# A change to a kernel

A Trainium2 kernel in raw Bass. Each change is traced through the code before it is run; then its result is given, and at the end why.

## The inputs

From the reference program:

~~~python
D_MODEL = 1024
BATCH = 1
SEQ = 512
DEPTH = 2
HEAD_DIM = 64
N_Q_HEADS = 8
N_KV_HEADS = 2
ATTN_WIDTH = N_Q_HEADS * HEAD_DIM
KV_WIDTH = N_KV_HEADS * HEAD_DIM
LRU_HEADS = 4
LRU_WIDTH = LRU_HEADS * HEAD_DIM
CONV_GROUPS = 4
CONV_WIDTH = CONV_GROUPS * HEAD_DIM
MIX_WIDTH = ATTN_WIDTH + LRU_WIDTH + CONV_WIDTH
IN_SPLITS = (ATTN_WIDTH, KV_WIDTH, KV_WIDTH, LRU_WIDTH, LRU_WIDTH, CONV_WIDTH, CONV_WIDTH, CONV_WIDTH)
IN_PROJ_WIDTH = sum(IN_SPLITS)
WINDOW = 128
BLOCK = 128
LRU_CONV_K = 4
SHORT_CONV_K = 3
LRU_C = 8.0
D_FF = ((8 * D_MODEL // 3 + 127) // 128) * 128
N_SUBLAYERS = 3
N_MOD = 3 * N_SUBLAYERS
EPS = 1e-6
NEG_INF = -1e30
GRID_W = 64
CTX_LEN = 256
N_MIXERS = 4
QBLOCK = 128
ROPE_BASE = 10000.0
LN_EPS = 1e-5
RMS_EPS = 1e-6
NEG_INF_2 = -1e30
DEEPNORM_ALPHA = (2.0 * DEPTH) ** 0.25
DEEPNORM_BETA = (8.0 * DEPTH) ** -0.25
MLA_HEADS = 16
MLA_NOPE_DIM = 64
MLA_ROPE_DIM = 32
MLA_V_DIM = 64
MLA_Q_LORA = 384
MLA_KV_LORA = 256
NA_HEADS = 16
NA_ROWS = 8
def setup_inputs(seed=0):
    out = dict(first_inputs(seed))
    for name, value in second_inputs(seed + 1).items():
        if name != "x":
            out[name + "_2"] = value
    return out
def setup_inputs(seed=0):
    import zlib
    import numpy as np
    out = dict(_drawn_inputs(seed))
    spreads = {}
    factors = {'attn_sinks': 2.971,
     'lru_gate_a_b': 8.0,
     'lru_gate_x_b': 8.0,
     'g_final': 2.831,
     'ctx_2': 5.454,
     'ada_b_2': 8.0,
     'ffn_conv_b_2': 37.583,
     'mla_q_norm_2': 8.0,
     'mla_kv_norm_2': 8.0,
     'mla_w_qb_2': 4.497,
     'na_rpb_2': 64.0}
    for name, (base, spread) in spreads.items():
        noise = np.random.default_rng([zlib.crc32(name.encode()), seed]).standard_normal(out[name].shape)
        drawn = base * np.exp(spread * noise) if base else spread * noise
        out[name] = jnp.asarray(drawn.astype(out[name].dtype))
    for name, factor in factors.items():
        out[name] = (out[name] * factor).astype(out[name].dtype)
    return out
~~~

## The kernel

This version passes the check below. Parts that the changes do not touch are left out, as marked.

~~~python
import numpy as np
import concourse.bass as bass
from concourse import mybir
F32 = mybir.dt.float32
F32R = mybir.dt.float32r
ACT = mybir.ActivationFunctionType
ALU = mybir.AluOpType
AX_X = mybir.AxisListType.X
ds = bass.ds
P = 128
D = 1024
S = 512
C = 256
KD = D // P
# ... lines 15 to 25 left out
NQ, HD = 8, 64
# ... lines 27 to 37 left out
LQ, LKV, NOPE, ROPE = 384, 256, 64, 32
DQ = NOPE + ROPE
# ... lines 40 to 53 left out
        self.eng, self.sem, self.n = eng, sem, 0
# ... lines 55 to 106 left out
    return dict(kind="gu", iters=n // 2, shapes=[(KD, 2 * P)] * 2, n=n, wait_h=norm_first, gemv=gemv, lanes=lanes, conv=conv, k0=k0, N=N, ctx=ctx,
                dma=lambda i, j: [(None, wp[:, :, ds((j if conv is None else 1 - j) * FF + k0 * P + (i * 2 if j else i) * (P if j else 2 * P), 2 * P)])],
                totals=dict(g_read=n // 2, product=n // 2, hid_hi=n // 2, hid_lo=n // 2,
                            g_affine=n // 2 if conv is not None else 0, g_conv=n // 2 if conv is not None else 0,
                            u_affine=n // 2 if conv is not None else 0,
                            **(dict(u_first=1, u_first_affine=1, first_product=1, first_hi=1, first_lo=1) if conv is not None else {})))
SUMS = {None: {}, "ln": {}, "square": dict(squared=KD, square_summed=1), "mean": dict(mean_summed=1)}
HT = S // 2
# ... lines 115 to 117 left out
    return dict(squared=KD - n, pre_summed=1)
# ... lines 119 to 123 left out
    return dict(kind="dn", iters=KD // 2, shapes=[(nk, P)] * 2, nk=nk, gate=gate, gemv=gemv, lanes=lanes, N=N, ctx=ctx, sums=sums, turns_rows=turns_rows, ctx_in=ctx_in,
                dma=lambda i, j: [(None, wp[:, k0:k0 + nk, ds(j * P + i * (2 * P), P)])],
                totals=dict(down0=KD // 2, down1=KD // 2, **(squares_before_tail(1) if sums == "square" else SUMS[sums]),
                            **(dict(hc_tr=KD // 2, hc_in=KD // 2) if turns_rows else {}), **(dict(h_full=KD, h_hi=KD, h_ready=KD) if ctx_in else {})))
def proj_step(dma, gate, ctx_gate=None, sums=None, order=tuple(range(KD))):
    return dict(kind="proj", iters=2, shapes=[(KD, 2 * P)] * 2, gate=gate, ctx_gate=ctx_gate, sums=sums, order=order, N=S, ctx=False,
                dma=dma, totals=dict(proj0=2, proj1=2, **(squares_before_tail(2) if sums == "square" else SUMS[sums])))
# ... lines 131 to 134 left out
def plan_block2(a, col, last_dn):
    steps = []
    for l in range(DEPTH):
# ... lines 138 to 142 left out
        ln = lambda n, p: col[f"ln{n}_{p}"] + l * KD
# ... lines 144 to 175 left out
    return dict(kind="mla_in", iters=1, shapes=[(KD, hi - lo) for lo, hi in spans] + [(KD, P)],
                dma=dma,
                totals=dict(low_out=4, low_sq=5, low_sum=2, low_dev=2, low_made=2, low_spread=2, low_full=5, low_hi=5, low_lo=5,
                            pe_rot=1, pe_key=1, rope_in=48))
def mla_step(a):
# ... lines 181 to 183 left out
    def dma(i, j):
        w, per, first, second = ((wq, DQ, NOPE, ROPE), (wkv, P, NOPE, HD))[j]
# ... lines 186 to 190 left out
    return dict(kind="mla", iters=n, shapes=[(3, PER * DQ), (2, PER * P)], dma=dma,
                totals=dict(fill_made=11 * n, fill_out=11 * n, q_rot=n,
                            s_made=pairs * n, s_max=units * n, s_exp=units * n, s_shared=units * n,
                            turned0=units * n, turned1=units * n, copied0=units * n, copied1=units * n,
                            s_weighted=pairs * n, s_kept=PER * n, h_hi=KD - 1, h_ready=KD - 1))
# ... lines 196 to 203 left out
        kind, n = NA_PANELS[j]
# ... lines 205 to 208 left out
    return dict(kind="na", iters=1, shapes=[(KD, 2 * P)] * len(NA_PANELS), dma=dma,
                totals=dict(fill_made=na_made(32), fill_out=33, bias_in0=PER // 2 * n * 16 * ROWS, bias_in1=PER // 2 * n * 16 * ROWS,
                            bias_made=2 * NA_ALL, na_mask=16, band_in=n * 16 * 4 * ROWS, s_biased=NA_ALL,
                            s_made=NA_ALL, s_max=NA_ALL, s_exp=NA_ALL, turned0=NA_ALL, turned1=NA_ALL,
                            copied0=NA_ALL, copied1=NA_ALL, s_weighted=NA_ALL, s_shared=NA_ALL, s_kept=KD, h_hi=KD, h_ready=NA_POOL, na_low=KD - NA_POOL))
# ... lines 214 to 237 left out
    kind, n = part[0], part[1]
# ... lines 239 to 246 left out
        tot.update(deviation=1)
    if mode == "ln_x":
        tot.update(centred=KD)
# ... lines 250 to 254 left out
        tot.update(x_new=KD)
    if mode in ("rms_h", "mod_h") or then:
        tot.update(h_full=KD, h_hi=KD, h_ready=KD)
    return dict(kind="norm", mode=mode, A=A, B=B, N=N, ctx=ctx, dst=dst, then=then, fused=fused, totals=tot)
def rms_step(then, tail, mods, g=None):
# ... lines 260 to 262 left out
        tot.update(half_used=1, half_added=1, squared=2 * n, square_summed=2)
    if g is not None:
        tot.update(x_new=KD)
    return dict(kind="rms", then=then, tail=tail, mods=mods, g=g, totals=tot)
# ... lines 267 to 270 left out
        tot.update(half_used=2)
    return dict(kind="ln", tail=tail, A=A, B=B, then=then, totals=tot)
def end_step(tail, g, b):
    return dict(kind="end", tail=tail, affine=(g, b),
                totals=dict(half_used=1, half_added=1, row_tr=8, row_copied=8, mean_made=2, row_squared=4, deviation=2, o_out=4, affine_in=32))
def mods_step(need, lo, hi, plus=(), half=()):
    return dict(kind="mods", need=need, spans=[(lo, hi, lo)] if isinstance(lo, int) else lo, plus=plus, half=half, totals={})
# ... lines 278 to 285 left out
        before = steps[-1] if l else None
# ... lines 287 to 308 left out
MIX_ORDER = (4, 5, 0, 1, 2, 6, 7, 3)
# ... lines 310 to 323 left out
    return dict(kind="mixer", iters=1, shapes=[(KD, 2 * P)] * 8, dma=dma, l=l, w=a["w_in"][l],
                totals=dict(in_evac=13, mix_fill=5, lconv=2, gates_mm=2, gates_r=2, gates_i=2, lru_t=1, lru_m=1, lru_q=1, lru_a=1, lru_s=1, v_turned=1, v_in=1,
                            gelu=1, y_lru=1, y_sc=1, lam_in=1, lam_exp=1, at_s_read=8, at_s=8, at_max=8, at_exp=8, at_p=8, at_t0=8, at_t1=8, at_pt0=8, at_pt1=8,
                            at_o=8, y_at=4, h_hi=8, h_ready=MIX_POOL, mix_low=KD - MIX_POOL, misc_in=160))
# ... lines 328 to 336 left out
def build(nc, a, out):
# ... lines 338 to 345 left out
    PLAN = plan_block1(a, col)
    PLAN = PLAN + plan_block2(a, col, PLAN[-1])
    ctx_panels = []
    n_panels, n_gemvs, group_first, raw_count, raw_user = 0, 0, [], [0] * 4, [None] * 4
    for st in PLAN:
# ... lines 351 to 355 left out
        if st.get("ctx") and st["kind"] in ("gu", "dn"):
            st["raw_at"] = {}
            for i in range(st["iters"]):
                for j in range(2):
                    panel = n_panels + 2 * i + j
# ... lines 361 to 385 left out
    for before, st in zip(streams, streams[1:]):
        st["cols_before"] = before["kind"] == "gu" and before["conv"] is not None
    for st, following in zip(streams, streams[1:] + [None]):
        st["following"] = following
    for before, st in zip(PLAN, PLAN[1:]):
        st["pre"] = before if before["kind"] in ("rms", "ln") else None
    totals = Counts()
    for st in PLAN:
# ... lines 394 to 396 left out
    base = (nc.sbuf_base + 63) // 64 * 64
# ... lines 398 to 409 left out
    h_hi = sb("h_hi", [P, KD * S], F32R)
# ... lines 411 to 423 left out
    squares = sb("squares", [P, 8, S], at=tmp)
# ... lines 425 to 431 left out
    mean_m = sb("mean_m", [P, P])
    eps = sb("eps", [P, 2])
# ... lines 434 to 518 left out
    half_nt = lambda n, h: prob_nt[:, n % 2, :, :, h * HD:(h + 1) * HD].rearrange("p g t q -> p (g t) q")
# ... lines 520 to 523 left out
    ps_all = nc.alloc_psum_tensor("ps_all", [P, 8, S], F32)
    ps_g, ps_u, ps_d = ps_all[:, 0:2, :], ps_all[:, 2:4, :], ps_all[:, 4:6, :]
    scaled = ps_all[:, 2:4, 0:HT]
    stats = ps_all[:, 7, :], ps_all[:, 5, :]
    dev_col, r_col, gs_col, ga_col = rstd[:, 0:4], rstd[:, 4:8], rstd[:, 8:8 + KD], rstd[:, 8 + KD:8 + 2 * KD]
    row_sums = rstd[:, 36:40]
# ... lines 530 to 536 stand in the diff
    low_stats = ps_s, ps_mod
    low_spread = (ps_g[:, 1, :], ps_s[:, 0:C]), (ps_u[:, 1, :], ps_mod[:, 0:C])
    low_dev, low_r = ([stat[:, 32 + 16 * m + 8 * n:32 + 16 * m + 8 * n + T // P] for n in range(2)] for m in range(2))
# ... lines 540 to 547 stand in the diff
        return (g + i, 0) if isinstance(i, int) else (g, i)
    def mixed(k):
        return mq[:, k, :] if k < 4 else lt[:, k - 4, :] if k < 6 else sxt[:, k - 6, :]
    def mix_rows(k, s=slice(0, S)):
# ... lines 552 to 554 left out
    def proj_rows(st, k, s=slice(0, S)):
        if st["order"] is MIX_ORDER:
            return mix_rows(k, s)
        return [t[:, k * S:(k + 1) * S][:, s] for t in ((h_hi, h_lo) if st["ctx_gate"] is None else (lat_hi, lat_lo))]
# ... lines 559 to 567 left out
        bank = (5, 4)[h] if t["kind"] == "dn" else (2, 4)[h] + k - (KD - 2)
# ... lines 569 to 574 left out
    def ahead(st, i, j, last):
        per = len(st["shapes"])
        if j + 2 < per:
            return st, i, j + 2
        if not last:
            return st, i + 1, j + 2 - per
        f = st["following"]
        return (f, 0, j + 2 - per) if f is not None else None
# ... lines 583 to 610 left out
    def _(sp):
        def load_panel(st, i, j):
# ... lines 613 to 616 left out
            elif in_parts(st):
                sp.wait_ge(sem["w_split_lo"], st["raw_at"][i, j][2] + 1)
            elif isinstance(i, int) and i == 0 and j < 2:
                if st["p0"]:
                    sp.wait_ge(sem["w_split_lo"], st["raw_before"][j] + 1)
            else:
                sp.wait_ge(sem["w_split_lo"], number(st, i, j) - 1)
# ... lines 624 to 656 left out
        for st in PLAN:
# ... lines 658 to 687 left out
                sp.wait_ge(sem["h_ready"], b["h_ready"])
# ... lines 689 to 714 left out
                sp.wait_ge(sem["h_ready"], b["h_ready"])
# ... lines 716 to 769 left out
    def _(pool):
        pool.memset(mean_m[:, :], 1.0 / D).then_inc(sem["consts"], 1)
        pool.memset(eps[:, 0:1], EPS_RMS).then_inc(sem["consts"], 1)
        pool.memset(eps[:, 1:2], EPS_LN).then_inc(sem["consts"], 1)
        pool.memset(gate_w[:, :, :, :], 0.0).then_inc(sem["consts"], 1)
        pool.memset(table[:, :, :], 0.0).then_inc(sem["table_zero"], 1)
        def split_lo(target):
# ... lines 777 to 779 left out
            if in_parts(st):
                pool.wait_ge(sem["w_part_hi"], number(st, i, j) + 1 - ctx_first)
                nc.gpsimd.tensor_tensor(part_view(w_lo, st, j, 0), raw_part(st, i, j, 0), part_view(w_hi, st, j, 0).bitcast(F32), ALU.subtract).then_inc(sem["w_part_lo"], 1)
                pool.wait_ge(sem["w_split_hi"], number(st, i, j) + 1)
                nc.gpsimd.tensor_tensor(part_view(w_lo, st, j, 1), raw_part(st, i, j, 1), part_view(w_hi, st, j, 1).bitcast(F32), ALU.subtract).then_inc(sem["w_split_lo"], 1)
                return
# ... lines 786 to 795 stand in the diff
            pool.wait_ge(sem["h_hi"], b["h_hi"] + n + 1)
            nc.gpsimd.tensor_tensor(lo[:, k * N:(k + 1) * N], full, hi[:, k * N:(k + 1) * N].bitcast(F32),
                                    ALU.subtract).then_inc(sem["h_ready"], 1)
        split_lo((streams[0], 0, 0))
        split_lo((streams[0], 0, 1))
        for st in PLAN:
# ... lines 802 to 811 left out
                    pool.wait_ge(sem["h_hi"], b["h_hi"] + n + 1)
# ... lines 813 to 828 left out
            elif st["kind"] == "na":
                def made(u):
                    i, m = u // NA_N, u % NA_N
                    pair, j = m // 4, m % 4
                    if j == 0:
                        pool.wait_ge(sem[f"bias_in{pair}"], b[f"bias_in{pair}"] + (i + 1) * (2 * 16 * ROWS))
# ... lines 835 to 872 left out
    def rms_act(st, b, act, split_hi_part):
        tail = st["tail"]
        def square(h):
# ... lines 876 to 880 left out
            for k in tail_of(tail):
                nc.scalar.activation(squares.rearrange("p k n -> p (k n)")[:, half(k, h)], x[:, half(k, h)], ACT.Square).then_inc(sem["squared"], 1)
        def deviation(h):
            act.wait_ge(sem["square_summed"], b["square_summed"] + h + 1)
            nc.scalar.activation(dev_col[:, 2 * h:2 * h + 2], stats[h][:, 0:2], ACT.Sqrt, bias=eps[:, 0:1]).then_inc(sem["deviation"], 1)
        def high(n):
# ... lines 887 to 889 left out
            nc.scalar.activation(h_hi[:, half(k, h)], scaled[:, n % 2, :], ACT.Identity, bias=modc[:, c0:c0 + 1]).then_inc(sem["h_hi"], 1)
# ... lines 891 to 896 left out
        for n in range(2 * KD):
# ... lines 898 to 900 left out
            if tail and n == 2:
                deviation(1)
            if n in (3, 6):
                split_hi_part(follow, n // 6)
    def ln_act(st, b, act, split_hi):
        tail = st["tail"]
        square_of = squares.rearrange("p k n -> p (k n)")
        def square(n):
            h, k = n // KD, n % KD
            act.wait_ge(sem["centred"], b["centred"] + n + 1)
# ... lines 911 to 917 stand in the diff
            nc.scalar.activation(h_hi[:, half(k, h)], scaled[:, n % 2, :], ACT.Identity, bias=lbs_col[:, k:k + 1]).then_inc(sem["h_hi"], 1)
        def keep(h):
            nc.scalar.activation(r_sb[:, h * HT:(h + 1) * HT], ln_stats[h][:, 0:HT], ACT.Copy).then_inc(sem["r_kept"], 1)
        nc.scalar.activation(rstd[:, 32:33], eps[:, 0:1], ACT.Sqrt)
# ... lines 922 to 939 stand in the diff
        def copied(f, t):
            act.wait_ge(sem["row_tr"], b["row_tr"] + 4 * f + t + 1)
            nc.scalar.activation(x_turned[:, t, f * S:(f + 1) * S], ps_all[:, ROW_BANKS[t], :], ACT.Identity, accum_out=sum_col[:, 4 * f + t:4 * f + t + 1]).then_inc(sem["row_copied"], 1)
        def square(t):
            act.wait_ge(sem["row_copied"], b["row_copied"] + 4 + t + 1)
            act.wait_ge(sem["mean_made"], b["mean_made"] + t // 2 + 1)
            nc.scalar.activation(squares[:, 2 * (t % 2):2 * (t % 2) + 2, :].rearrange("p a b -> p (a b)"), x_turned[:, t, :], ACT.Square,
                                 bias=mean_col[:, t:t + 1], accum_out=var_col[:, t:t + 1]).then_inc(sem["row_squared"], 1)
        def deviation(h):
            act.wait_ge(sem["row_squared"], b["row_squared"] + 2 * h + 2)
            nc.scalar.activation(dev_col[:, 2 * h:2 * h + 2], var_col[:, 2 * h:2 * h + 2], ACT.Sqrt, bias=eps[:, 1:2], scale=1.0 / D).then_inc(sem["deviation"], 1)
        nc.scalar.activation(rstd[:, 32:33], eps[:, 0:1], ACT.Sqrt)
# ... lines 952 to 963 left out
    def mixer_act(st, b, act, split_hi):
        l = st["l"]
        dest = dict(lx=lx[:, :, :], q0=mq[:, 0:2, :], q1=mq[:, 2:4, :], sc=sct, sx=sxt, sb=sbt, lg=lg)
        def evac(j):
            act.wait_ge(sem["panel_used"], st["p0"] + j + 1)
            pair = (ps_g, ps_u)[j % 2]
            if MIX_PANELS[j] == "kv":
                nc.scalar.activation(mk[:, :], pair[:, 0, :], ACT.Copy)
                nc.scalar.activation(vt[:, :], pair[:, 1, :], ACT.Copy).then_inc(sem["in_evac"], 1)
            else:
                nc.scalar.activation(dest[MIX_PANELS[j]], pair[:, :, :], ACT.Copy).then_inc(sem["in_evac"], 1)
# ... lines 975 to 985 left out
        def gate(m, to, bias, done):
            for c in range(2):
                act.wait_ge(sem["gates_mm"], b["gates_mm"] + m + 1)
                nc.scalar.activation(to[:, c, :], ps_all[:, GATE_BANKS[m][c], :], ACT.Sigmoid, bias=bc(bias, c)).then_inc(sem[done], 1)
# ... lines 990 to 999 left out
        def first_copy(h):
# ... lines 1001 to 1003 left out
            nc.scalar.activation(att_t[:, h % 2, :, 0:HD], ps_d[:, 0, :].rearrange("p (t q) -> p t q", q=HD), ACT.Copy).then_inc(sem["at_pt0"], 1)
# ... lines 1005 to 1059 left out
    def mla_in_act(st, b, act, split_hi):
# ... lines 1061 to 1069 left out
        def deviation(n):
# ... lines 1071 to 1106 left out
    def mla_act(st, b, act, split_hi):
# ... lines 1108 to 1135 left out
        def exps(u, g):
# ... lines 1137 to 1143 left out
            pair = ps_all[:, 2 * g:2 * g + 2, :].rearrange("p b n -> p (b n)")
            W = C if ctx else T
            nc.scalar.activation(prob[n % 2][:, g, 0:W], pair[:, C:C + W], ACT.Exp,
                                 bias=stat[:, at + 1:at + 2], accum_out=stat[:, at + 2:at + 3]).then_inc(sem["s_exp"], 1)
# ... lines 1148 to 1257 left out
    def _(act):
# ... lines 1259 to 1272 left out
        def split_hi(target):
            if target is None:
                return
            st, i, j = target
            if in_parts(st):
                split_first(target)
                split_second(target)
                return
            act.wait_ge(sem[f"raw_in{j % 2}"], raw_need(st, i, j))
            if not (st["p0"] == 0 and isinstance(i, int) and i == 0 and j < 2):
                act.wait_ge(sem["panel_used"], number(st, i, j) - 1)
            nc.scalar.activation(w_view(w_hi, j % 2, st["shapes"][j]), raw_view(st, i, j),
                                 ACT.Copy).then_inc(sem["w_split_hi"], 1)
# ... lines 1286 to 1315 left out
        for st in PLAN:
# ... lines 1317 to 1368 left out
            elif st["kind"] == "gu":
# ... lines 1370 to 1382 left out
                def one(i, last):
# ... lines 1384 to 1396 left out
                    else:
# ... lines 1398 to 1407 left out
                        if last:
                            affine = lambda c: nc.scalar.activation(prod_t[:, c, 0:N], ps_u[:, c, 0:N], ACT.Identity,
                                                                    scale=colv[:, wc + 2 * FC + st["k0"] + c + i * 2:wc + 2 * FC + st["k0"] + c + i * 2 + 1],
                                                                    bias=colv[:, bc + st["k0"] + c + i * 2:bc + st["k0"] + c + i * 2 + 1])
# ... lines 1412 to 1642 left out
    def mla_pe(st, b, pe, triple):
# ... lines 1644 to 1691 left out
        def scores(u):
# ... lines 1693 to 1704 left out
            first, second = (lambda g: ps_all[:, 2 * g, C:2 * C]), (lambda g: ps_all[:, 2 * g + 1, :])
# ... lines 1706 to 1763 left out
        for u in range(U):
# ... lines 1765 to 1779 left out
            for c, k in LAT_FILLS.get(u, ()):
                pe.wait_ge(sem["fill_out"], b["fill_out"] + outs_upto(PASSES - 1, "k_odd"))
                pe.wait_ge(sem["w_split_lo"], st["following"]["p0"] + 1)
# ... lines 1783 to 1788 left out
    def na_pe(st, b, pe, triple, sum_squares):
        p0 = st["p0"]
        def fill(f, bank):
            parts = na_parts(f)
            if parts is None:
# ... lines 1794 to 1806 stand in the diff
                        ins = triple(ps, whi[:, k, P:2 * P], wlo[:, k, P:2 * P], *x_in, first, last)
                    elif part[0] == "kc":
                        ins = triple(half_ps, whi[:, k, P:2 * P], wlo[:, k, P:2 * P], *c_in, first, last)
                    else:
                        t = part[2]
                        tok = [u[:, t * P:(t + 1) * P] for u in c_in] if t < 2 else [u[:, (t - 2) * P:(t - 1) * P] for u in x_in]
                        ins = triple(half_ps, *tok, whi[:, k, :], wlo[:, k, :], first, last)
                if na_ends(part):
# ... lines 1815 to 1817 left out
        def scores(u):
            i, n = u // NA_N, u % NA_N
            pair, j = n // 4, n % 4
# ... lines 1821 to 1848 left out
        def weigh(u):
            i, n = u // NA_N, u % NA_N
            pair, j = n // 4, n % 4
# ... lines 1852 to 1863 left out
        for f, bank in enumerate(NA_BANKS):
# ... lines 1865 to 1867 left out
            if f == 0:
                ln = st["before"]
                pe.wait_ge(sem["centred"], ln["base"]["centred"] + KD)
# ... lines 1871 to 1873 left out
        for u in range(NA_ALL):
# ... lines 1875 to 1879 left out
            for c, k in NA_PROJ.get(u, ()):
                pe.wait_ge(sem["fill_out"], b["fill_out"] + 33)
                pe.wait_ge(sem["w_split_lo"], st["following"]["p0"] + 1)
# ... lines 1883 to 1891 left out
    def _(pe):
# ... lines 1893 to 1956 left out
        def sums_of(st, b, i, name, last=False):
# ... lines 1958 to 1961 left out
            for j in range(2):
                if st["sums"] == "mean":
                    pe.wait_ge(sem[f"{name}{j}"], b[f"{name}{j}"] + i + 1)
                for c in range(per):
                    k = j * per + c
                    if st["sums"] == "square":
                        pe.wait_ge(sem["squared"], b["squared"] + i * (2 * per) + k + 1)
# ... lines 1969 to 1971 left out
            if last:
                ins.then_inc(sem["square_summed" if st["sums"] == "square" else "mean_summed"], 1)
# ... lines 1974 to 1981 left out
        def sum_squares(st):
            b, N = st["base"], st["N"]
            for k in range(KD):
                pe.wait_ge(sem["squared"], b["squared"] + k + 1)
                ins = nc.tensor.matmul(ps_s[:, 0:N], mean_m[:, :], squares_of(st)[:, k, 0:N], start=(k == 0), stop=(k == KD - 1))
            ins.then_inc(sem["square_summed"], 1)
        def sum_half(st, h):
# ... lines 1989 to 1992 left out
            for m, k in enumerate([0] + ks):
                if m:
                    pe.wait_ge(sem["squared"], b["squared"] + h * len(ks) + m)
# ... lines 1996 to 1998 left out
            ins.then_inc(sem["square_summed"], 1)
# ... lines 2000 to 2004 left out
        def rms_pe(st):
# ... lines 2006 to 2009 left out
            pe.wait_ge(sem["w_split_lo"], last + 1)
# ... lines 2011 to 2015 left out
            order = tuple(range(tail["nk"])) if dn else tail["order"]
# ... lines 2017 to 2032 left out
        def ln_pe(st):
# ... lines 2034 to 2036 left out
            pe.wait_ge(sem["w_split_lo"], last + 1)
            pe.wait_ge(sem["proj1"], b["proj1"] - 1)
            pe.wait_ge(sem["deviation"], b["deviation"])
# ... lines 2040 to 2042 left out
            for h in range(2):
                if h:
                    pe.wait_ge(sem["proj0"], b["proj0"])
                for c in range(2):
                    cc = slice(c * P, (c + 1) * P)
                    for k in range(KD):
                        m = proj_rows(tail, k, slice(h * HT, (h + 1) * HT))
                        ins = triple(ps_all[:, (2, 4)[h], c * HT:(c + 1) * HT], whi[:, k, cc], wlo[:, k, cc], *m, k == 0, k == KD - 1)
                        if h == 1 and c == 0 and k == 2:
                            pe.wait_ge(sem["half_added"], b["half_added"] + 1)
# ... lines 2053 to 2064 stand in the diff
                            mean_of(kk, 0)
                ins.then_inc(sem["panel_used" if h and tail["ctx_gate"] is None else "half_used"], 1)
            ln_spread(st, 0)
            pe.wait_ge(sem["proj1"], b["proj1"])
# ... lines 2069 to 2071 left out
        def end_pe(st):
# ... lines 2073 to 2076 left out
            pe.wait_ge(sem["w_split_lo"], tail["p0"] + 2 * tail["iters"])
# ... lines 2078 to 2083 left out
            for h in range(2):
                for k in range(nk):
                    m = [t[:, half(k, h)] for t in (hid_hi, hid_lo)]
                    ins = triple(ps_all[:, 2 + h, 0:HT], whi[:, k, :], wlo[:, k, :], *m, k == 0, k == nk - 1)
# ... lines 2088 to 2094 left out
                        pe.wait_ge(sem["half_added"], b["half_added"] + 1)
                        for t in (0, 1):
                            turn(t, KD - 1).then_inc(sem["row_tr"], 1)
                ins.then_inc(sem["panel_used" if h else "half_used"], 1)
# ... lines 2099 to 2115 stand in the diff
                ins = nc.tensor.matmul(ln_stats[h][:, t * P:(t + 1) * P], r_col[:, 2 * h + t:2 * h + t + 1].broadcast_to([P, P]), ident[:, :], start=True, stop=True)
            ins.then_inc(sem["r_spread"], 1)
        def first_panel(st, banks, j=0):
            pre = st["pre"]
            nb = pre["base"]
            whi, wlo = (w_view(t, j, st["shapes"][j]) for t in (w_hi, w_lo))
            for h in range(2):
                for k in range(KD):
                    n = h * KD + k
                    mhi, mlo = (t[:, half(k, h)] for t in (h_hi, h_lo))
                    outs = [b_[:, h * HT:(h + 1) * HT] for b_ in banks]
                    pe.wait_ge(sem["h_hi"], nb["h_hi"] + n + 1)
                    for c, o in enumerate(outs):
                        cc = slice(c * P, (c + 1) * P)
                        nc.tensor.matmul(o, whi[:, k, cc], mhi, start=(k == 0), stop=False)
                        nc.tensor.matmul(o, wlo[:, k, cc], mhi, start=False, stop=False)
                    if pre["kind"] == "ln" and pre["tail"]["ctx_gate"] is not None and h == 0:
                        tail_hi, tail_lo = (w_view(t, 1, pre["tail"]["shapes"][1]) for t in (w_hi, w_lo))
                        for c, kk in CTX_TAIL[k]:
                            cc, ctx = slice(c * P, (c + 1) * P), [t[:, kk * C:(kk + 1) * C] for t in (oc_hi, oc_lo)]
# ... lines 2136 to 2147 stand in the diff
                    if pre["tail"] and st["kind"] != "mla_in" and n == 1:
                        sum_half(pre, 1)
                    if pre["tail"] and st["kind"] != "mla_in" and n == 4:
                        spread_half(pre, 1)
            return ins
        def triple(o, whi, wlo, mhi, mlo, first, last):
            nc.tensor.matmul(o, whi, mhi, start=first, stop=False)
# ... lines 2155 to 2157 left out
        for st in PLAN:
# ... lines 2159 to 2170 left out
            elif kind == "norm" and st["mode"] != "mod_h":
                if "mean_summed" in st["totals"]:
                    sum_means(st)
                if st["mode"] == "ln_x":
                    pe.wait_ge(sem["centred"], b["centred"] + KD)
                if "squared" in st["totals"]:
                    sum_squares(st)
            elif kind == "gu":
                N, p0 = st["N"], st["p0"]
                inner = st.get("inner")
                def one(i, last):
                    for j, bank in enumerate((ps_g, ps_u)):
                        if st["ctx"]:
                            pe.wait_ge(sem["w_part_lo"], p0 + i * 2 + j + 1 - ctx_first)
                        else:
                            pe.wait_ge(sem["w_split_lo"], p0 + i * 2 + j + 1)
# ... lines 2187 to 2194 left out
                        if st["conv"] is not None and last and j == 1:
                            for c in range(2):
                                cc = slice(c * P, (c + 1) * P)
                                for k in range(KD):
                                    if st["ctx"] and k == KD // 2:
                                        if c:
                                            ins.then_inc(sem["part_used"], 1)
                                        else:
                                            pe.wait_ge(sem["w_split_lo"], p0 + i * 2 + j + 1)
# ... lines 2204 to 2207 left out
                        for k in range(KD):
                            if st["wait_h"] and j == 0 and not st["pre"]:
                                pe.wait_ge(sem["h_ready"], b["h_ready"] - KD + k + 1)
                            if st["ctx"] and k == KD // 2:
                                ins.then_inc(sem["part_used"], 1)
                                pe.wait_ge(sem["w_split_lo"], p0 + i * 2 + j + 1)
# ... lines 2214 to 2218 left out
                        if inner and j == 1 and isinstance(i, int) and i == 0:
                            pe.wait_ge(sem["centred"], inner["base"]["centred"] + KD)
# ... lines 2221 to 2234 left out
            elif kind == "dn":
                N, p0, nk = st["N"], st["p0"], st["nk"]
                inner = st.get("inner")
                def first_two():
# ... lines 2239 to 2243 left out
                    for j in range(2):
                        pe.wait_ge(sem["w_part_lo"], p0 + j + 1 - ctx_first)
                        pe.wait_ge(sem[f"down{j}"], b[f"down{j}"])
                        for k in range(nk - 2 if j == 0 else nk // 2):
                            if j == 0 and k % 2 == 0:
                                pe.wait_ge(sem["hid_lo"], b["hid_lo"] - (nk - k) // 2 + 1)
                            if j == 0 and k == nk // 2:
                                pe.wait_ge(sem["w_split_lo"], p0 + 1)
                            ins = row(j, k)
                            if k == nk // 2 - 1:
                                ins.then_inc(sem["part_used"], 1)
# ... lines 2255 to 2258 left out
                    pe.wait_ge(sem["w_split_lo"], p0 + 2)
# ... lines 2260 to 2262 left out
                def one(i, last):
# ... lines 2264 to 2266 left out
                    for j in range(2):
                        if st["ctx"]:
                            pe.wait_ge(sem["w_part_lo"], p0 + i * 2 + j + 1 - ctx_first)
                        else:
                            pe.wait_ge(sem["w_split_lo"], p0 + i * 2 + j + 1)
                        pe.wait_ge(sem[f"down{j}"], b[f"down{j}"] + i)
                        whi, wlo = (w_view(t, j, st["shapes"][j]) for t in (w_hi, w_lo))
                        for k in range(nk):
# ... lines 2275 to 2281 left out
                            if st["ctx"] and k == nk // 2:
                                ins.then_inc(sem["part_used"], 1)
                                pe.wait_ge(sem["w_split_lo"], p0 + i * 2 + j + 1)
# ... lines 2285 to 2289 left out
                    if inner and inner["ctx"] and i == 0:
                        pe.wait_ge(sem["centred"], inner["base"]["centred"] + KD)
# ... lines 2292 to 2305 left out
                    sums_of(st, b, st["iters"] - 1, "down", True)
                if st["gemv"] is not None and st["sums"] != "square":
                    reduce_gemv(st)
            elif kind == "proj":
# ... lines 2310 to 2316 stand in the diff
                        for n, k in enumerate(() if tail else st["order"]):
                            if i == 0 and j == 0:
                                made, late = (MIX_POOL, "mix_low") if st["order"] is MIX_ORDER else (NA_POOL, "na_low") if st["ctx_gate"] is None else (KD + KD // 2, None)
                                if n < made:
# ... lines 2321 to 2326 stand in the diff
                                    continue
                                cc = slice(c * P, (c + 1) * P)
                                ins = triple(proj_bank(st, i, j, c), whi[:, k, cc], wlo[:, k, cc], *m, n == 0, n == KD - 1)
                        if tail and st["ctx_gate"] is not None:
                            break
                        if st["ctx_gate"] is not None:
                            for c in range(2):
                                cc = slice(c * P, (c + 1) * P)
# ... lines 2335 to 2368 left out
    def rms_dve(st, b, dve, ch):
# ... lines 2370 to 2382 left out
        def turn_over(h):
            dve.wait_ge(sem["deviation"], b["deviation"] + h + 1)
            V.reciprocal(r_col[:, 2 * h:2 * h + 2], dev_col[:, 2 * h:2 * h + 2]).then_inc(sem["r_made"], 1)
        def full(n):
# ... lines 2387 to 2394 left out
            V.scalar_tensor_tensor(scaled[:, n % 2, :], x[:, half(k, h)], s_, stats[h][:, 0:HT], ALU.mult, ALU.mult).then_inc(sem["h_full"], 1)
# ... lines 2396 to 2493 left out
    def end_dve(st, b, dve, ch):
# ... lines 2495 to 2507 left out
        def centred(t):
# ... lines 2509 to 2544 left out
    def mixer_dve(st, b, dve, ch):
# ... lines 2546 to 2580 left out
        def soften(u):
# ... lines 2582 to 2586 left out
            bias = alibi[:, :, :].rearrange("p (g h) k -> p g h k", g=2)[:, :, i, :]
# ... lines 2588 to 2655 left out
    def conv_taps(st, b, i, dve, ch, last_one=False, between=None):
# ... lines 2657 to 2659 left out
        for half, (ready, t_, ps, off) in enumerate((("g_affine", gate_t, ps_g, FC), ("u_affine", prod_t, ps_u, 0))):
# ... lines 2661 to 2667 left out
            tok = []
# ... lines 2669 to 2723 left out
    def mla_dve(st, b, dve, ch):
# ... lines 2725 to 2732 left out
        def most(u, g):
# ... lines 2734 to 2736 left out
            pair = ps_all[:, 2 * g:2 * g + 2, :].rearrange("p b n -> p (b n)")
# ... lines 2738 to 2771 left out
    def na_dve(st, b, dve, ch):
        V = nc.vector
        s_ = lambda n, t: stat[:, 8 * (n % 2) + 2 * t:8 * (n % 2) + 2 * t + 2]
        def most(n):
            dve.wait_ge(sem["s_made"], b["s_made"] + n + 1)
            dve.wait_ge(sem["bias_made"], b["bias_made"] + 2 * n + 2)
            pair = ps_all[:, 2 * (n % 2):2 * (n % 2) + 2, :]
# ... lines 2779 to 3127 left out
~~~

## The check

Each version is built for the chip and then run in the instruction-level simulator with its race detector on. The run must end, and the outputs must be finite and agree with the reference within bounds. A version can fail by a data race, a semaphore race, a deadlock, NaN or inf, wrong values, a read of memory that it has not written, or a refusal by the build. The simulator fills memory that was never written with NaN and refuses most reads of bytes that still belong to an earlier tile.

## Change 1, to the kernel above

~~~diff
--- before.py
+++ after.py
@@ -530,7 +530,7 @@
     sum_col, var_col, mean_col, both_col = rstd[:, 40:48], rstd[:, 48:52], rstd[:, 52:56], rstd[:, 56:60]
     ROW_BANKS = (0, 1, 6, 7)
     lgs_col, lga_col, lbs_col, lgb_col = (small[:, 128 + n * KD:128 + (n + 1) * KD] for n in range(4))
-    ln_stats = ps_all[:, 5, :], ps_all[:, 7, :]
+    ln_stats, late_sums = (ps_all[:, 5, :], ps_all[:, 7, :]), ps_all[:, 3, :]
     ps_mod, ps_s = ps_all[:, 6, :], ps_all[:, 7, :]
     acc_ps = ps_all[:, 7, :].rearrange("p (t n) -> p t n", t=2)
     acc_first = ps_all[:, 3, :].rearrange("p (t n) -> p t n", t=2)
@@ -540,8 +540,9 @@
     names = sorted(set(totals.at) | {"raw_in0", "raw_in1", "raw_in2", "raw_in3", "w_split_hi", "w_split_lo", "panel_used",
                                      "gemv_in0", "gemv_in1", *(f"first_in{n}" for n in range(PROLOGUE)), "c_in", "gemv_done", "gemv_reduced", "fold_made", "rows_in", "const_in", "x_rows_in", "c_rows_in",
                                      "consts", "act_chain", "dve_chain", "pool_chain", "stored", "table_in", "table_zero", "wide_in",
-                                     "part_used", "w_part_hi", "w_part_lo"})
+                                     "part_used", "w_part_hi", "w_part_lo", "na_quarter", "mix_quarter"})
     sem = {n: nc.alloc_semaphore(n) for n in names}
+    mix_projs = [st for st in PLAN if st["kind"] == "proj" and st["order"] is MIX_ORDER]
     def layer_of(g):
         return ("w_mod", g // MOD_PANELS) if g < G_ADA else ("ada_w_2", (g - G_ADA) // ADA_PANELS)
     def whole(g, i):
@@ -786,10 +787,18 @@
             pool.wait_ge(sem["w_split_hi"], number(st, i, j) + 1)
             nk = st["shapes"][j][0]
             edges = [nk * t // 4 for t in range(5)]
-            for first, end in zip(edges, edges[1:]):
+            bounds = list(zip(edges, edges[1:]))
+            mixed_first = st["kind"] == "proj" and st["order"] is MIX_ORDER and i == 0 and j == 0
+            if mixed_first:
+                bounds = [(4, 6), (0, 2), (2, 4), (6, 8)]
+            for m, (first, end) in enumerate(bounds):
                 if first < end:
                     v = lambda t: w_view(t, j % 2, st["shapes"][j])[:, first:end, :]
                     ins = nc.gpsimd.tensor_tensor(v(w_lo), raw_view(st, i, j)[:, first:end, :], v(w_hi).bitcast(F32), ALU.subtract)
+                    if st["kind"] == "na" and j == 0 and m < 3:
+                        ins.then_inc(sem["na_quarter"], 1)
+                    if mixed_first and m < 3:
+                        ins.then_inc(sem["mix_quarter"], 1)
             ins.then_inc(sem["w_split_lo"], 1)
         def h_low(b, n, k, N, full, to):
             hi, lo = to
@@ -911,7 +920,7 @@
             nc.scalar.activation(square_of[:, half(k, h)], x[:, half(k, h)], ACT.Square).then_inc(sem["squared"], 1)
         def deviation(h):
             act.wait_ge(sem["square_summed"], b["square_summed"] + h + 1)
-            nc.scalar.activation(dev_col[:, 2 * h:2 * h + 2], ln_stats[h][:, 0:2], ACT.Sqrt, bias=eps[:, 1:2]).then_inc(sem["deviation"], 1)
+            nc.scalar.activation(dev_col[:, 2 * h:2 * h + 2], (ln_stats[0], late_sums)[h][:, 0:2], ACT.Sqrt, bias=eps[:, 1:2]).then_inc(sem["deviation"], 1)
         def high(n):
             h, k = n // KD, n % KD
             act.wait_ge(sem["h_full"], b["h_full"] + n + 1)
@@ -922,18 +931,15 @@
         for k in range(KD):
             square(k)
         deviation(0)
-        if tail["ctx_gate"] is None:
-            split_hi(ahead(tail, 1, 1, True))
         for n in range(2 * KD):
             high(n)
             if n < 4:
                 square(KD + 2 * n)
                 square(KD + 2 * n + 1)
-            if n == KD - 2:
+            if n == KD - 3:
                 deviation(1)
             if n == KD - 1:
-                if tail["ctx_gate"] is not None:
-                    split_hi(ahead(tail, 1, 1, True))
+                split_hi(ahead(tail, 1, 1, True))
                 keep(0)
         keep(1)
     def end_act(st, b, act):
@@ -1794,13 +1800,18 @@
                 return
             for m, part in enumerate(parts):
                 panel = na_panel(part)
-                pe.wait_ge(sem["w_split_lo"], p0 + panel + 1)
+                if f:
+                    pe.wait_ge(sem["w_split_lo"], p0 + panel + 1)
                 whi, wlo = (w_view(t, panel % 2, st["shapes"][panel]) for t in (w_hi, w_lo))
                 ps, half_ps = ps_all[:, bank, :], ps_all[:, bank, m * C:(m + 1) * C]
                 for k in range(KD):
                     x_in = [t[:, k * S:(k + 1) * S] for t in (h_hi, h_lo)]
                     c_in = [t[:, k * C:(k + 1) * C] for t in (ch_hi, ch_lo)]
                     first, last = k == 0, k == KD - 1
+                    if f == 0 and k == KD - 2:
+                        pe.wait_ge(sem["w_split_lo"], p0 + panel + 1)
+                    elif f == 0 and k % 2 == 0:
+                        pe.wait_ge(sem["na_quarter"], k // 2 + 1)
                     if part[0] == "q":
                         ins = triple(ps, whi[:, k, 0:P], wlo[:, k, 0:P], *x_in, first, last)
                     elif part[0] == "k":
@@ -2053,12 +2064,12 @@
                             for kk in (KD - 2, KD - 1):
                                 mean = mean_of(kk, 0)
                             mean.then_inc(sem["mean_summed"], 1)
-                        if h == 1 and c == 1 and k == 4:
+                        if h == 1 and c == 1 and k == KD - 2:
                             pe.wait_ge(sem["centred"], b["centred"] + KD)
                             for kk in range(KD - 2):
                                 mean_of(kk, 1)
-                        if h == 1 and c == 1 and k == KD - 2:
-                            ln_squares(st, 0)
+                        if h == 1 and c == 1 and k < KD - 2:
+                            ln_squares(st, k)
                     if h == 0 and c == 0:
                         pe.wait_ge(sem["proj0"], b["proj0"])
                         for kk in (4, 5):
@@ -2099,17 +2110,23 @@
             pe.wait_ge(sem["down1"], b["down1"])
             for t in (2, 3):
                 turn(t, KD - 1).then_inc(sem["row_tr"], 1)
-        def ln_squares(st, h):
-            b = st["base"]
-            pe.wait_ge(sem["squared"], b["squared"] + (h + 1) * KD)
-            if h:
-                pe.wait_ge(sem["centred"], b["centred"] + 2 * KD)
-            for t in range(2):
-                for q in range(2):
-                    tok = slice(h * HT + t * P + q * HD, h * HT + t * P + (q + 1) * HD)
-                    for k in range(KD):
-                        ins = nc.tensor.matmul(ln_stats[h][q * HD:(q + 1) * HD, t:t + 1], squares[:, k, tok], mean_m[:, 0:1], start=(k == 0), stop=(k == KD - 1))
-            ins.then_inc(sem["square_summed"], 1)
+        def ln_squares(st, part):
+            each = [(t, q, k) for t in range(2) for q in range(2) for k in range(KD)]
+            mine = each[len(each) * part // 6:len(each) * (part + 1) // 6]
+            pe.wait_ge(sem["squared"], st["base"]["squared"] + (KD if part else 6))
+            for t, q, k in mine:
+                tok = slice(t * P + q * HD, t * P + (q + 1) * HD)
+                ins = nc.tensor.matmul(ln_stats[0][q * HD:(q + 1) * HD, t:t + 1], squares[:, k, tok], mean_m[:, 0:1], start=(k == 0), stop=(k == KD - 1))
+            if part == 5:
+                ins.then_inc(sem["square_summed"], 1)
+        def ln_squares_late(st, pair):
+            pe.wait_ge(sem["squared"], st["base"]["squared"] + KD + 2 * pair + 2)
+            for k in (2 * pair, 2 * pair + 1):
+                for t in range(2):
+                    ins = nc.tensor.matmul(late_sums[:, t:t + 1], squares[:, k, HT + t * P:HT + (t + 1) * P], mean_m[:, 0:1],
+                                           start=(k == 0 and t == 0), stop=(k == KD - 1 and t == 1))
+            if pair == 3:
+                ins.then_inc(sem["square_summed"], 1)
         def ln_spread(st, h):
             pe.wait_ge(sem["r_made"], st["base"]["r_made"] + h + 1)
             for t in range(2):
@@ -2136,12 +2153,12 @@
                             ins = triple(ps_mod[:, c * C:(c + 1) * C], tail_hi[:, kk, cc], tail_lo[:, kk, cc], *ctx, kk == 0, kk == KD - 1)
                         if (1, KD - 1) in CTX_TAIL[k]:
                             ins.then_inc(sem["panel_used"], 1)
+                    if pre["kind"] == "ln" and 1 <= n <= 4:
+                        ln_squares_late(pre, n - 1)
                     pe.wait_ge(sem["h_ready"], nb["h_ready"] + n + 1)
                     for c, o in enumerate(outs):
                         ins = nc.tensor.matmul(o, whi[:, k, c * P:(c + 1) * P], mlo, start=False, stop=(k == KD - 1))
                     if pre["kind"] == "ln":
-                        if n == KD - 4:
-                            ln_squares(pre, 1)
                         if n == KD - 2:
                             ln_spread(pre, 1)
                         continue
@@ -2310,7 +2327,9 @@
                 p0 = st["p0"]
                 def one(i):
                     for j, bank in enumerate((ps_g, ps_u)):
-                        pe.wait_ge(sem["w_split_lo"], p0 + i * 2 + j + 1)
+                        mixed_first = st["order"] is MIX_ORDER and i == 0 and j == 0
+                        if not mixed_first:
+                            pe.wait_ge(sem["w_split_lo"], p0 + i * 2 + j + 1)
                         pe.wait_ge(sem[f"proj{j}"], b[f"proj{j}"] + i)
                         whi, wlo = (w_view(t, j, st["shapes"][j]) for t in (w_hi, w_lo))
                         tail = st["sums"] == "ln" and i == 1 and j == 1
@@ -2321,6 +2340,10 @@
                                     pe.wait_ge(sem["h_ready"], b["h_ready"] - made + n + 1)
                                 else:
                                     pe.wait_ge(sem[late], b[late] - KD + n + 1)
+                            if mixed_first and n == 5:
+                                pe.wait_ge(sem["w_split_lo"], p0 + 1)
+                            elif mixed_first and n in (0, 2, 4):
+                                pe.wait_ge(sem["mix_quarter"], 3 * mix_projs.index(st) + n // 2 + 1)
                             m = proj_rows(st, k)
                             for c in range(2):
                                 if i == 0 and j == 0 and (c, k) in st.get("filled", ()):
~~~

### Trace

1. The hunks in order.
 - Names: `late_sums = ps_all[:, 3, :]` (bank 3). `ln_stats` keeps banks 5 and 7.
 - Semaphores `na_quarter` and `mix_quarter`; list `mix_projs`.
 - Pool `split_lo`: quarter increments for `na` j=0 and for the first panel of a MIX_ORDER proj, whose quarters are reordered (4,6),(0,2),(2,4),(6,8).
 - ACT `deviation(1)` reads `late_sums[:, 0:2]` and runs at n=5 instead of n=6. The next high split always comes at n=7.
 - PE `fill` for f=0: quarter waits.
 - PE `ln_pe`: `ln_squares(st, k)` in six parts for k<6; the half-1 means move from k=4 to k=6.
 - PE `ln_squares` is split up, and `ln_squares_late` is new (bank 3, columns 0 and 1).
 - PE `first_panel`: `ln_squares_late(pre, n - 1)` at n=1..4, replacing `ln_squares(pre, 1)` at n=4.
 - PE proj: waits on `mix_quarter`.

2. Mixer quarters. MIX_ORDER is (4, 5, 0, 1, 2, 6, 7, 3). At n=0 PE waits for 3x+1, and Pool's first piece covers k=4,5, which n=0,1 use. At n=2 the need is 3x+2 with piece (0,2), for k=0,1. At n=4 it is 3x+3 with piece (2,4), for k=2. At n=5 the wait is `w_split_lo` p0+1, carried by the last piece (6,8), for k=6, 7 and then 3. Each proj adds three increments, and `mix_projs.index(st)` is 0 or 1 for successive layers; the dicts hold distinct `dma` closures, so they compare unequal. Every piece is read after its own count. Closed.

3. NA quarters. With nk=8 the edges are 0,2,4,6,8. PE needs counts 1, 2, 3 at k=0,2,4, and `w_split_lo` at k=6. Pool issues the pieces after waiting on `w_split_hi`, so the high panel is covered too. The count has no per-step base, which holds if the plan has one `na` step. The plan lines that decide this are left out, as is `na_panel` for f=0. Nothing printed contradicts it.

4. Six-part squares for half 0. `each` has 2*2*8 = 32 items. Part 0 is items 0..4 (32*1//6 = 5), which are t=0,q=0,k=0..4, and its wait is squared >= 6: k up to 4 is covered. Parts 1 to 5 wait for KD=8. The last part is items 26..31, ending at t=1,q=1,k=7, and raises `square_summed`. The parts run in item order on one queue, so each start precedes its own accumulation. Groups (t, q) occupy quadrants 2q and 2q+1. A start for t=1 clears bits over that bank and those quadrants, but the t=0 group there is finished by then: the order is t0q0, t0q1, t1q0, t1q1. Sound.

5. Does `ln_squares_late` accumulate correctly on its own? At pair 0 the first matmul is k=0,t=0 with start, clearing the bits of bank 3 on all four quadrants. Then k=0,t=1 has start false and finds its column's bit clear, so it overwrites. All later ones add. The Trainium skill's PSUM page describes exactly this idiom of one `first_mm` with disjoint columns. M is 128 and N is 1, so column t receives token sums for 128 tokens. The arithmetic is fine if nobody else touches those columns and no other matmul with start falls in that bank between the pairs.

6. Who else uses bank 3 columns 0 and 1 in this phase? The printed definition is `scaled = ps_all[:, 2:4, 0:HT]`, with HT=256. So `scaled[:, 0, :]` is bank 2, columns 0..255, and `scaled[:, 1, :]` is bank 3, columns 0..255. In `ln_act`, `high(n)` reads `scaled[:, n % 2, :]`, so n=1,3,5,7,... read bank 3, columns 0..255. Columns 0 and 1 are the ones `late_sums[:, t:t + 1]` writes. The bytes overlap.

7. Timing of the overlap. The ACT queue runs high(0), squares 8,9, high(1), squares 10,11, high(2), squares 12,13, high(3), squares 14,15, high(4), high(5), deviation(1). PE at n=1 waits `h_hi` >= base+2, then squared >= KD+2, and writes pair 0 into bank 3. At n=2 it waits `h_hi` >= base+3 (high(2) done) and squared >= KD+4, which squares 10,11 have met before high(2), and writes pair 1. ACT still has squares 12,13 and then high(3), which reads bank 3, columns 0..255. Is there a wait putting pair 1 before high(3)? `high` waits on `h_full` only, a count of products made for it in `scaled`; PE raises nothing between pairs 0 and 2, since `square_summed` comes only at pair 3. So pair 1 (and pair 0) is unordered with high(3).

8. Could the producer of `h_full` wait for PE? The DVE code for `ln` is left out, but whatever fills `scaled` for n=3 must finish before high(3), and the printed PE code gives no semaphore at pair 0 or 1 on which it could wait. The only signal is at pair 3, issued at n=4 after `h_hi` >= base+5, meaning high(4) is done, hence high(3) and its product as well. Making product 3 wait on that signal would be a cycle. So the write of odd product 3 into bank 3 lies unordered beside pair 0 or pair 1, or falls between pairs and overwrites the partial sums.

9. Is there also a value effect? If product 3 lands after pair 0, columns 0 and 1 hold scaled activations with the `has_written` bits still set, since the skill's PSUM page says vector and scalar writes leave the bits alone. Later pairs would add onto those. `deviation(1)` at n=5 would then take the root of garbage, possibly negative. The same page makes simultaneous access by two engines to one bank and quadrant a collision, even at disjoint columns; here the columns coincide.

10. The rest of `ln`. `deviation(1)` after high(5) waits for `square_summed` +2. PE raises that at n=4, whose preceding waits are `h_hi` +5 and squared KD+8, all issued earlier on ACT, so no cycle appears. `ln_spread(pre, 1)` at n=6 still writes bank 7 through `ln_stats[1]`. The split at n=7 waits for `panel_used`; for the ctx variant it stood there before, and for the other variant PE raises it at the end of `ln_pe`.

11. Weighing. The quarter semaphores and the six-part sums close, with one count left to hidden plan lines. The late sums sit in the ping-pong buffer `scaled[:, 1, :]`, and no wait separates PE's writes from the product write and the ACT read of n=3. This holds on every schedule, since the missing edge depends on no timing. Wrong or non-finite values would come behind it. The forecast is a data race in bank 3 as the first failure.

Verdict before the run: it fails with a data race (chance of passing: 5 in 100).

### Result

The version failed with a data race.

~~~text
PsumBankConflict: PSUM bank conflict (core 0): PE WRITE(ps_all) and the earlier DVE READ(ps_all) both use PSUM bank 3, partitions 0-31, and nothing orders them: the earlier instruction is DVE instruction #2652 and engine PE is only synchronized with DVE instructions through #2648.
Prior Instruction I-29673 : DVE TensorScalarPtr wait:S[h_hi]>=154 out=[dt.float32r@h_lo_52_set+512:[[4096, 128], [1, 256]]] in=[dt.float32@ps_all_set+1536:[[4096, 128], [1, 256]], dt.float32@small_112_set+145:[[256, 128], [1, 1]], dt.float32@h_hi_51_set+512:[[4096, 128], [1, 256]]] op0=AluOpType.add reverse0=False op1=AluOpType.subtract reverse1=False apply_transpose=False is_tensor_scalar_addr=False is_scalar_tensor_tensor=True is_tensor_tensor_scan=False negate_second_output=False  update:S[h_ready]++1
Current Instruction I-18229 :  PE Matmult wait:S[squared]>=66 out=[dt.float32@ps_all_set+1536:[[4096, 128], [1, 1]]] in=[dt.float32@mean_m_70_set:[[128, 128], [1, 1]], dt.float32@squares_62_set+256:[[4096, 128], [1, 128]]] start_tensor_calc=True stop_tensor_calc=False tile_size=(128, 128) tile_position=(0, 0) 
~~~

## Trying a fix

Step 6 found this overlap: `ps_all_set+1536` is bank 3, column 0. PE instruction I-18229 is pair 0's start; DVE instruction #2652, I-29673, reads `scaled[:, 1, :]` for `h_lo+512`, n=1. Bank 7 avoids the product buffer, but needs back the removed `centred` wait for `2 * KD`.

~~~diff
--- before.py
+++ after.py
@@ -531,5 +531,5 @@
     ROW_BANKS = (0, 1, 6, 7)
     lgs_col, lga_col, lbs_col, lgb_col = (small[:, 128 + n * KD:128 + (n + 1) * KD] for n in range(4))
-    ln_stats, late_sums = (ps_all[:, 5, :], ps_all[:, 7, :]), ps_all[:, 3, :]
+    ln_stats, late_sums = (ps_all[:, 5, :], ps_all[:, 7, :]), ps_all[:, 7, :]
     ps_mod, ps_s = ps_all[:, 6, :], ps_all[:, 7, :]
     acc_ps = ps_all[:, 7, :].rearrange("p (t n) -> p t n", t=2)
@@ -2121,4 +2121,6 @@
                 ins.then_inc(sem["square_summed"], 1)
         def ln_squares_late(st, pair):
+            if pair == 0:
+                pe.wait_ge(sem["centred"], st["base"]["centred"] + 2 * KD)
             pe.wait_ge(sem["squared"], st["base"]["squared"] + KD + 2 * pair + 2)
             for k in (2 * pair, 2 * pair + 1):
~~~

Bank 7 held these sums before, after the same `centred` count, and `ln_spread(pre, 1)` still waits for `r_made` before overwriting them. The new risk is waiting at n=1 for all centred parts, but ACT needs them before high(4), and nothing printed makes them wait for later PE work. Left-out readers of bank 7 and the `na_quarter` count remain the main doubts; neither seems likely to fail. Chance of passing: 82 in 100.

The patched version passed the check.

The run confirms that the overlap is gone and that the added wait causes no deadlock in the simulator; the patched version was not run on a chip. The patch cures the fault. Pair 0 now waits until all of half 1 is centred. That bank 7 needs this wait is inferred from the removed line, since its readers are left out, and no run tested the wait alone.

## Why change 1 failed

The code defines `scaled = ps_all[:, 2:4, 0:HT]`, so odd n use bank 3. A write there needs a wait that covers every earlier reader of that bank on another engine.

In `first_panel` pair 0 comes before the wait for `h_ready` base+n+1. At n=1, PE has waited only for `h_ready` base+1; its `h_hi` and `squared` counts are raised by ACT. Before the change the late sums went to `ln_stats[1]`, bank 7, outside `scaled`, behind the `centred` wait.

A chip could be harmed: the skill's PSUM page says two engines in one bank and quadrant at the same time collide, and colliding readers mostly get wrong data. Later odd products can also overwrite the partial sums (not run).

The trace in hindsight. The forecast was right, and step 6 decided it. Steps 7 and 11 built the race on n=3, "the product write and the ACT read of n=3". The message names the DVE low-part read of n=1, which the trace never considered; its DVE line is left out. Step 11's "no wait separates PE's writes from the product write and the ACT read of n=3" is also false for pairs 2 and 3: PE issues pair 2 at n=3 only after `h_hi` base+4, so after high(3). Only pairs 0 and 1 lack that wait.

Step 8's "The only signal is at pair 3" is overstated. `first_panel` also prints `ins.then_inc(sem["panel_used"], 1)` when `(1, KD - 1) in CTX_TAIL[k]`, though only with a ctx_gate. Step 8 also rests on left-out DVE lines.

Step 3 leaned on a hidden count of `na` steps, and step 2 on unseen closures; the patched version keeps both semaphore schemes, so those doubts settle for the simulator. Step 10 lists only the `h_hi` and `squared` waits before pair 3; PE has also waited for `h_ready` base+4 at n=3, which DVE raises at least in part, so "all issued earlier on ACT" does not cover every wait. Step 9's value effect is not run.

To carry over. When partial sums move to another PSUM bank, list every view that overlaps it, ping-pong buffers included. For each read or write of that bank by another engine, find the wait that orders it against every new write and every new read: one before the new access if that access comes first, and one before that access if it comes later.
